# A change to a kernel

A Trainium2 kernel in raw Bass. Each change is traced through the code before it is run; then its result is given, and at the end why.

## The inputs

From the reference program:

~~~python
D_MODEL = 1024
BATCH = 1
SEQ = 512
DEPTH = 2
CHUNK = 64
N_EVEN = (DEPTH + 1) // 2
N_ODD = DEPTH // 2
LRU_WIDTH = 512
LRU_BLOCKS = 8
LRU_BLOCK = LRU_WIDTH // LRU_BLOCKS
LRU_CONV = 4
LRU_C = 8.0
SB_HEADS = 8
SB_HEAD_DIM = 64
SB_WIDTH = SB_HEADS * SB_HEAD_DIM
SB_QBLOCK = 128
EVEN_IN = 2 * LRU_WIDTH + 3 * SB_WIDTH
EVEN_MIX = LRU_WIDTH + SB_WIDTH
SW_HEADS = 16
SW_KV_HEADS = 4
SW_GROUPS = SW_HEADS // SW_KV_HEADS
SW_HEAD_DIM = 64
SW_WINDOW = 128
SW_WINDOW_CHUNKS = SW_WINDOW // CHUNK
ODD_IN = (SW_HEADS + 2 * SW_KV_HEADS) * SW_HEAD_DIM
ROPE_THETA = 10000.0
D_FF = 2816
FFN_CONV = 3
RMS_EPS = 1e-6
kernel_name = "hybrid_rglru_stickbreak_swa_convffn"
~~~

The reference program's inputs, by name, type and shape:

~~~text
x: float32 [1, 512, 1024]
positions: int32 [1, 512]
even_w_in: float32 [1, 1024, 2560]
even_conv_w: float32 [1, 4, 512]
even_conv_b: float32 [1, 512]
lru_w_a: float32 [1, 8, 64, 64]
lru_b_a: float32 [1, 8, 64]
lru_w_x: float32 [1, 8, 64, 64]
lru_b_x: float32 [1, 8, 64]
lru_lambda: float32 [1, 512]
even_w_out: float32 [1, 1024, 1024]
odd_w_qkv: float32 [1, 1024, 1536]
odd_sinks: float32 [1, 16]
odd_w_o: float32 [1, 1024, 1024]
ffn_w_up: float32 [2, 1024, 5632]
ffn_conv_w: float32 [2, 3, 5632]
ffn_conv_b: float32 [2, 5632]
ffn_w_down: float32 [2, 2816, 1024]
norm_mix_pre: float32 [2, 1024]
norm_mix_post: float32 [2, 1024]
norm_ffn_pre: float32 [2, 1024]
norm_ffn_post: float32 [2, 1024]
~~~

## The kernel

This version passes the check below. Parts that the changes do not touch are left out, as marked.

~~~python
from contextlib import ExitStack
import numpy as np
import concourse.bass as bass
from concourse import mybir
F32 = mybir.dt.float32
F32R = mybir.dt.float32r
BF16 = mybir.dt.bfloat16
I32 = mybir.dt.int32
ALU = mybir.AluOpType
ACT = mybir.ActivationFunctionType
AX = mybir.AxisListType
P = 128
T = 512
D = 1024
DT = D // P
TT = T // P
LRU = 512
LT = LRU // P
HD = 64
# ... lines 20 to 22 left out
FT = F // P
# ... lines 24 to 32 left out
WIDE_K = [(0, 4), (4, 8), (8, 12), (12, 16), (16, 20), (20, FT)]
WIDE_TAIL = 4
N_IN, N_OUT, N_UP, N_DOWN, N_QKV = 10, 4, FT, 4 * len(DOWN_K), 6
U_IN = 0
U_OUT = [N_IN, 0]
U_UP = [U_OUT[0] + N_OUT, 0]
U_DOWN = [U_UP[0] + N_UP, 0]
U_QKV = U_DOWN[0] + N_DOWN
U_OUT[1] = U_QKV + N_QKV
U_UP[1] = U_OUT[1] + N_OUT
U_DOWN[1] = U_UP[1] + N_UP
N_UNITS = U_DOWN[1] + N_DOWN
G_SHIFT = N_DOWN - 4
HALF = T // 2
# ... lines 47 to 51 left out
def group_of(u):
    shift = 0
    for layer in range(2):
        if u >= U_DOWN[layer] + N_DOWN:
            shift += G_SHIFT
        elif u >= U_DOWN[layer]:
            return U_DOWN[layer] - shift + (u - U_DOWN[layer]) // len(DOWN_K)
# ... lines 59 to 68 left out
def post_squares(bi):
    return 8 * bi
def post_sums(bi):
    return (0, 12, 12 + 8)[bi]
def last_square(bi, h):
    return 6 + h if bi == 1 else 4 + 3 * h
# ... lines 75 to 82 left out
def dmas_of(u):
    for layer in range(2):
        if U_UP[layer] <= u < U_DOWN[layer]:
# ... lines 86 to 95 left out
def build(nc, io, out):
# ... lines 97 to 133 left out
    narrow = place("narrow", [P, 10, 8], F32)
# ... lines 135 to 144 left out
    sumsq = place("sumsq", [P, T], F32)
# ... lines 146 to 157 left out
    sq = [at(f"sq{b}", [P, T], F32, tmp0 + (0, 2, 3)[b] * T * 4) for b in range(3)]
# ... lines 159 to 176 left out
    kT = [inbig("kT0", [P, T], F32), sumsq] + [at(f"kT{2 + i}", [P, T], F32, tmp0 + (2 + i) * T * 4) for i in range(2)]
# ... lines 178 to 190 left out
    warm = at("warm", [P, HALF], F32, big0)
# ... lines 192 to 206 left out
    ang, turns, angc = (at(n, [P, T], F32, big0 + (24 + i) * T * 4) for i, n in enumerate(("ang", "turns", "angc")))
    for layer in range(2):
# ... lines 209 to 212 left out
    for slots, t in ((w_lo, hx_lo), (w_raw, hx_lo_f32)):
        for u in (U_LAST_OUT, U_OUT_END):
            assert OWN_SLOT.index(u) == len(slots) - RING
            slots.append(t[:, :, HALF:T].rearrange("p k (b n) -> p k b n", b=2))
# ... lines 217 to 235 left out
    m_tok = at("m_tok", [P, TT, D], F32, m_at)
    x_tok = at("x_tok", [P, TT, D], F32, m_at + TT * D * 4)
    last_gain = at("last_gain", [P, D], F32, tables_at)
    ps = es.enter_context(nc.psum_tensor("ps", [P, 8 * T], F32))
    def bank(b, n=1):
# ... lines 241 to 244 left out
    def wide_bank(half, t):
        g = group_of(U_DOWN[1])
        if half == 0:
            return bank((group_banks(g), group_banks(g) + 1, 6, 7)[t])
        return bank((group_banks(g + 2), group_banks(g + 2) + 1, turn_bank(0), turn_bank(1))[t])
    def turn_bank(i):
        return group_banks(group_of(U_DOWN[1]) + 1) + i % 2
    def tokens_of(h):
        return slice(HALF * h, HALF * h + HALF)
# ... lines 254 to 285 left out
    w_hi_done, w_lo_done, unit_done, group_evac = (sem(n) for n in (
        "w_hi_done", "w_lo_done", "unit_done", "group_evac"))
# ... lines 288 to 294 left out
    psq_done, psum_done, pms_mm, pstd_done, prcol_done, pdiag_done, pbc_mm = (sem(n) for n in (
        "psq_done", "psum_done", "pms_mm", "pstd_done", "prcol_done", "pdiag_done", "pbc_mm"))
    ahalf_mm, ahalf_evac = sem("ahalf_mm"), sem("ahalf_evac")
    psq_last = sem("psq_last")
# ... lines 299 to 316 left out
    last_gain_in, xtok_mm, xtok_copied, mtok_mm, mtok_sq, mtok_done = (sem(n) for n in (
        "last_gain_in", "xtok_mm", "xtok_copied", "mtok_mm", "mtok_sq", "mtok_done"))
    tok_sum, tok_std, tok_rms, out_done, stored = (sem(n) for n in ("tok_sum", "tok_std", "tok_rms", "out_done", "stored"))
    PHASES = [U_IN, U_OUT[0], U_UP[0], U_DOWN[0], U_QKV, U_OUT[1], U_UP[1], U_DOWN[1]]
# ... lines 321 to 334 left out
    def y_tokens(t, s):
        kv, hf = s // 2, s % 2
        return t[:, 2 * kv:2 * kv + 2, HALF * hf:HALF * hf + HALF].rearrange("p g (c t) -> p g c t", t=CHUNK)
# ... lines 338 to 342 left out
    def first_piece(n):
        return n % 2, slice(2 * (n // 2), 2 * (n // 2) + 2)
# ... lines 345 to 352 left out
    def _(sp_):
        def slot_free(u, i=None, per=0):
            if i is not None:
                sp_.wait_ge(unit_done, i * per + (u - RING + 1))
            elif slot_before(u) >= 0:
                sp_.wait_ge(unit_done, slot_before(u) + 1)
# ... lines 359 to 361 left out
        def cols(w, c0, n=2 * P):
            c = slice(c0, c0 + n) if isinstance(c0, int) else bass.ds(c0, n)
# ... lines 364 to 366 left out
        def load_cols(u, w, c0):
            slot_free(u)
            load(u, cols(w, c0), whole(slot(u)))
# ... lines 370 to 373 left out
        for q in range(4):
            sp_.dma_start(x_in[:, :, 256 * q:256 * q + 256], xv[:, :, 256 * q:256 * q + 256]).then_inc(x_loaded[q], 16)
            for n in (2 * q, 2 * q + 1):
                u, ks = first_piece(n)
                sp_.dma_start(w_raw[u][:, ks].rearrange("p k b n -> p k (b n)"),
                              cols(w_in, order[u])[:, ks]).then_inc(first_in[n], 16)
# ... lines 380 to 391 left out
        for layer in range(2):
# ... lines 393 to 401 left out
        for g, name in enumerate(("lru_w_a", "lru_w_x")):
# ... lines 403 to 413 left out
        for layer in range(2):
            if layer == 1:
# ... lines 416 to 421 left out
                for j, c0 in enumerate((D, 0, D + KV * HD, 256)):
# ... lines 423 to 437 left out
                sp_.wait_ge(unit_done, U_QKV + N_QKV)
                load_cols(U_LAST_OUT, io["odd_w_o"][0], 768)
                sp_.wait_ge(rope_done, 12)
                sp_.dma_start(last_gain[:], io["norm_ffn_post"][1:2, :].broadcast_to([P, D])).then_inc(last_gain_in, 16)
            if layer == 0:
                for j in range(N_OUT):
                    if U_OUT[0] + j == U_OUT_END:
                        sp_.wait_ge(unit_done, N_IN)
                    load_cols(U_OUT[0] + j, io["even_w_out"][0], 256 * j)
            w_up = io["ffn_w_up"][layer]
            def load_up(u, j, i=None):
                slot_free(u, i, RING)
                for b in range(2):
                    load(u, cols(w_up, j * P + F * b, P), w_raw[slot(u)][:, :, b, :])
            if layer == 0:
                sp_.wait_ge(av_mm, PAIRS)
            else:
                sp_.wait_ge(o_mm, SW_STEPS)
            for j in range(4):
                load_up(U_UP[layer] + j, j)
            with sp_.Fori(0, 6) as i:
                for j in range(RING):
                    load_up(U_UP[layer] + 4 + j, i * RING + (4 + j), i)
            w_down = io["ffn_w_down"][layer]
            if layer == 1:
                for half in range(2):
                    for c, (k0, k1) in enumerate(WIDE_K):
                        u = U_DOWN[1] + len(WIDE_K) * half + c
                        slot_free(u)
                        src = w_down[k0 * P:k1 * P, T * half:T * half + T].rearrange("(k p) n -> p k n", p=P)
                        load(u, src, wide(w_raw[slot(u)])[:, 0:k1 - k0])
                continue
            with sp_.Fori(0, 4) as i:
                for c, (k0, k1) in enumerate(DOWN_K):
                    u = U_DOWN[layer] + c
                    slot_free(u, i, RING)
                    src = w_down[k0 * P:k1 * P, bass.ds(i * 256, 256)].rearrange("(k p) n -> p k n", p=P)
                    load(u, src, whole(slot(u), k1 - k0))
        for t in range(TT):
            for h in range(2):
                half = slice(h * D // 2, (h + 1) * D // 2)
                sp_.wait_ge(out_done, 2 * t + h + 1)
                sp_.dma_start(out[0, P * t:P * t + P, half], m_tok[:, t, half]).then_inc(stored, 16)
        sp_.wait_ge(stored, 16 * 2 * TT)
    @block.gpsimd
    def _(pool):
        def pre_norm(p):
            for i in range(1, DT):
                pool.wait_ge(sq_done, DT * p + i + 1)
                if i == 1:
                    if p:
                        pool.wait_ge(pms_mm, 2 * p)
                    ins = pool.tensor_tensor(sumsq[:], sq[0][:], sq[1][:], ALU.add)
                else:
                    pool.wait_ge(sum_done, pre_sums(p) + i - 1)
                    ins = pool.tensor_tensor(sumsq[:], sumsq[:], sq[i % 2][:], ALU.add)
                ins.then_inc(sum_done, 1)
        def whole_sums(bi, n):
            for i in range(1, n):
                pool.wait_ge(psq_done, post_squares(bi) + i + 1)
                if i == 1:
                    pool.wait_ge(ms_mm, bi + 1)
                    ins = pool.tensor_tensor(sumsq[:], sq[0][:], sq[1][:], ALU.add)
                else:
                    pool.wait_ge(psum_done, post_sums(bi) + i - 1)
                    ins = pool.tensor_tensor(sumsq[:], sumsq[:], sq[i % 3][:], ALU.add)
                ins.then_inc(psum_done, 1)
        def half_sums(bi, h):
            for j in range(2):
                q = 2 + 3 * h + j
                pool.wait_ge(psq_done, post_squares(bi) + q + 1)
                for b in range(2):
                    pool.wait_ge(psum_done, post_sums(bi) + 1 + 6 * h + 2 * j + b)
                    pool.tensor_tensor(sumsq[:, tokens_of(h)], sumsq[:, tokens_of(h)], sq[q % 3][:, tokens_of(b)], ALU.add).then_inc(psum_done, 1)
        def last_sum(bi, h):
            q = last_square(bi, h)
            pool.wait_ge(psq_done, post_squares(bi) + q + 1)
            pool.wait_ge(psum_done, post_sums(bi) + (5 + 2 * h if bi == 1 else 5 + 6 * h))
            pool.tensor_tensor(sumsq[:, tokens_of(h)], sumsq[:, tokens_of(h)], sq[q % 3][:, 0:HALF], ALU.add).then_inc(psum_done, 1)
            if h == 0:
                pool.wait_ge(psq_last, 2 * bi + 1)
                pool.wait_ge(psum_done, post_sums(bi) + 6)
                pool.tensor_tensor(sumsq[:, 0:HALF], sumsq[:, 0:HALF], sq[q % 3][:, HALF:T], ALU.add).then_inc(psum_done, 1)
        pre_norm(0)
        whole_sums(0, 2)
        half_sums(0, 0)
        last_sum(0, 0)
        half_sums(0, 1)
        last_sum(0, 1)
        pre_norm(1)
        whole_sums(1, 6)
        last_sum(1, 0)
        last_sum(1, 1)
        pre_norm(2)
        whole_sums(2, 2)
        half_sums(2, 0)
        last_sum(2, 0)
        half_sums(2, 1)
        last_sum(2, 1)
        pre_norm(3)
    @block.scalar
    def _(act):
        def split_hi(u, k=UK, i=None, per=RING, cnt=0):
            s = slot(u)
            at_ = loaded_at(u)
            act.wait_ge(w_loaded[s], at_ if i is None else i * cnt + at_)
            act.activation(w_hi[s][:, 0:k], w_raw[s][:, 0:k], ACT.Copy).then_inc(w_hi_done, 1)
        def square(p, i, src):
            if i >= 2:
                act.wait_ge(sum_done, pre_sums(p) + max(1, i - 2))
            elif p:
                act.wait_ge(pms_mm, 2 * p)
            act.activation(sq[i % 2][:], src, ACT.Square).then_inc(sq_done, 1)
        def root(p):
            act.wait_ge(ms_mm, p + 1)
            act.activation(std[:], bank(7)[:, 0:TT], ACT.Sqrt, scale=1.0 / D, bias=eps).then_inc(std_done, 1)
        def post_square(bi, q, src):
            if q < 3:
                act.wait_ge(ms_mm, bi + 1)
            elif bi == 1:
                act.wait_ge(psum_done, post_sums(bi) + max(1, q - 3))
            elif q == 7:
                act.wait_ge(psum_done, post_sums(bi) + 7)
            else:
                act.wait_ge(psum_done, post_sums(bi) + {3: 1, 4: 1, 5: 3, 6: 5}[q])
            if q in (last_square(bi, 0), last_square(bi, 1)):
                act.activation(sq[q % 3][:, 0:HALF], src[:, 0:HALF], ACT.Square).then_inc(psq_done, 1)
                act.activation(sq[q % 3][:, HALF:T], src[:, HALF:T], ACT.Square).then_inc(psq_last, 1)
                return
            act.activation(sq[q % 3][:], src, ACT.Square).then_inc(psq_done, 1)
        def post_root(bi, h):
            act.wait_ge(pms_mm, 2 * bi + h + 1)
            act.activation(std[:, 2 * h:2 * h + 2], bank(7)[:, 2 * h:2 * h + 2], ACT.Sqrt, scale=1.0 / D, bias=eps).then_inc(pstd_done, 1)
        eps = narrow[:, 9, 0:1]
        def first_split_hi(n):
            u, ks = first_piece(n)
            act.wait_ge(first_in[n], 16)
            act.activation(w_hi[u][:, ks], w_raw[u][:, ks], ACT.Copy).then_inc(piece_signal(n, first_hi, w_hi_done), 1)
        act.dma_start(vrow[0:16, 0, :], io["norm_mix_pre"].rearrange("l (i c) -> (l i) c", c=P)).then_inc(pregain_in, 16)
        act.preload_act_table_set("sqrt_and_others")
        for i in range(2):
            first_split_hi(i)
            if i == 0:
                act.wait_ge(vec_done, 1)
            act.wait_ge(xt_mm, i + 1)
            act.activation(hx_hi[:, i, :], bank(6 + i), ACT.Identity, scale=gain(0, 0, i)).then_inc(hx_hi_done, 1)
        for i in range(2, DT):
            if i % 2 == 0:
                first_split_hi(i)
            act.wait_ge(xt_copied, i - 1)
            square(0, i - 2, x[:, i - 2, :])
            act.wait_ge(xt_copied, i + 1)
            act.activation(hx_hi[:, i, :], x[:, i, :], ACT.Identity, scale=gain(0, 0, i)).then_inc(hx_hi_done, 1)
            if i % 2 == 0:
                first_split_hi(i + 1)
        for i in (DT - 2, DT - 1):
            square(0, i, x[:, i, :])
        split_hi(2)
        root(0)
        act.wait_ge(setup_v, 1)
        act.activation(narrow[:, 1, 0:LT], narrow[:, 0, 0:LT], ACT.Exp, scale=-1.0).then_inc(setup_a, 1)
        def sines():
            act.wait_ge(setup_v, 3)
            act.activation(sin_t[:], ang[:], ACT.Sin).then_inc(setup_a, 1)
            act.activation(cos_t[:], angc[:], ACT.Sin).then_inc(setup_a, 1)
        def z_of(h):
            return bank(sb_set(h), 3)[:, 0:SPAN]
        def sb_softplus(h):
            act.wait_ge(z_mm, h // 2 + 1)
            if h >= 2:
                act.wait_ge(cum_mm, h - 1)
            t = sp[h % 2]
            act.activation(t[:], z_of(h), ACT.Abs).then_inc(abs_done, 1)
            act.wait_ge(abs_done, h + 1)
            act.activation(t[:], t[:], ACT.Exp, scale=-1.0).then_inc(exp_done, 1)
            act.wait_ge(exp_done, h + 1)
            act.activation(t[:], t[:], ACT.Ln, bias=1.0).then_inc(ln_done, 1)
        def sb_hi(h):
            act.wait_ge(sp_done, h + 1)
            if h >= 2:
# ... lines 618 to 632 left out
        def lru_gates():
            for t in range(LT):
                for b, (dst, bias) in enumerate(((lru_r, V_BA), (lru_i, V_BX))):
# ... lines 636 to 692 left out
        def whole_squares(bi, i, u):
            for b in range(2):
                if b == 0:
                    act.wait_ge(m_first, full_tiles(bi) + i + 1)
                else:
                    act.wait_ge(unit_done, u + 1)
                post_square(bi, 2 * i + b, bank(group_banks(group_of(u)) + b))
        def half_square(bi, h, j, u):
            if h == 0:
                act.wait_ge(ahalf_mm, a_halves(bi) + j + 1)
            else:
                act.wait_ge(unit_done, u + 1)
            post_square(bi, 6 + h if bi == 1 else 2 + 3 * h + j, out_half_bank(u, h))
        def half_out(bi, h, j, u):
            i = 3 if bi == 1 else 1 + j
            half_square(bi, h, j, u)
            act.activation(m[:, 2 * i:2 * i + 2, tokens_of(h)], halves(out_half_bank(u, h)),
                           ACT.Copy).then_inc(group_evac if h else ahalf_evac, 1)
        def raw(i):
            u = ROPE_UNITS[i]
            act.wait_ge(unit_done, u + 1)
# ... lines 714 to 718 left out
        def boundary(bi, which, layer, last, splits):
            def hi(h, i):
                act.wait_ge(x_new, 2 * DT * bi + DT * h + i + 1)
                act.activation(hx_hi[:, i, tokens_of(h)], x[:, i, tokens_of(h)], ACT.Identity,
# ... lines 723 to 725 left out
            for j, v in enumerate(last):
# ... lines 727 to 753 left out
        def ffn_up(layer, j, u, i=None):
# ... lines 755 to 771 left out
        def token_squares(half, t):
            if half == 0 and t == TT - 1:
                act.wait_ge(unit_done, U_DOWN[1] + len(WIDE_K))
            else:
                act.wait_ge(mtok_mm, (TT - 1) * half + t + 1)
            if TT * half + t >= 2:
                act.wait_ge(mtok_sq, TT * half + t - 1)
            act.activation(sq[t % 2][:], wide_bank(half, t), ACT.Square, accum_out=narrow[:, t, half:half + 1]).then_inc(mtok_sq, 1)
        def last_down():
            n = len(WIDE_K)
            for half in range(2):
                for c in range(n):
                    v = U_DOWN[1] + n * half + c + 2
                    if v < N_UNITS:
                        k0, k1 = WIDE_K[(c + 2) % n]
# ... lines 787 to 794 left out
                for t in range(TT):
                    token_squares(half, t)
                    if half == 1:
                        act.wait_ge(tok_sum, t + 1)
                        act.activation(std[:, t:t + 1], narrow[:, t, 4:5], ACT.Sqrt, scale=1.0 / D, bias=eps).then_inc(tok_std, 1)
        def ffn(layer):
# ... lines 801 to 810 left out
            for mp in range(4):
                for c in range(3):
                    u = U_DOWN[0] + 3 * mp + c
                    v = u + 2
                    if v < U_DOWN[0] + N_DOWN:
# ... lines 816 to 826 left out
        act.wait_ge(unit_done, U_V + 1)
# ... lines 828 to 833 left out
        def sw_exp(s):
# ... lines 835 to 839 left out
            for e in range(8):
                kw = sw_kw(s, e % 4)
                act.activation(prob[s % 2][:, e, 0:kw], bk[:, e, 0:kw], ACT.Exp, bias=narrow[:, o, e:e + 1],
                               accum_out=narrow[:, o + 1, e:e + 1]).then_inc(p_done, 1)
            act.wait_ge(sinkm_done, s + 1)
            act.activation(narrow[:, o + 2, 0:8], narrow[:, o + 3, 0:8], ACT.Exp).then_inc(ex_done, 1)
# ... lines 846 to 874 left out
    def _(dve):
# ... lines 876 to 885 left out
        def split_columns(u):
            s = slot(u)
            dve.wait_ge(w_hi_done, u + 1)
            for b, done in enumerate((up_first, w_lo_done)):
# ... lines 890 to 909 left out
        dve.memset(narrow[:, 9, 0:1], EPS)
# ... lines 911 to 945 left out
        dve.scalar_tensor_tensor(out=narrow[:, 0, 0:LT], in0=lam, scalar=-1.0, in1=lam, op0=ALU.mult, op1=ALU.max).then_inc(setup_v, 1)
# ... lines 947 to 955 left out
        def rotary_angles():
# ... lines 957 to 964 left out
            step(dve.tensor_scalar(turns[:], ang[:], float(1 / (2 * np.pi)), magic, ALU.mult, ALU.add))
            step(dve.tensor_scalar(turns[:], turns[:], -magic, None, ALU.add))
            for c in (c1, c2, c3):
                step(dve.scalar_tensor_tensor(out=ang[:], in0=turns[:], scalar=-c, in1=ang[:], op0=ALU.mult, op1=ALU.add))
            step(dve.tensor_scalar(turns[:], ang[:], float(np.pi / 2), -2 * float(np.pi), ALU.is_gt, ALU.mult))
            step(dve.scalar_tensor_tensor(out=angc[:], in0=ang[:], scalar=float(np.pi / 2), in1=turns[:], op0=ALU.add, op1=ALU.add))
            step(dve.tensor_scalar(ang[:], ang[:], pi, -pi, ALU.min, ALU.max))
            dve.tensor_scalar(angc[:], angc[:], pi, -pi, ALU.min, ALU.max).then_inc(setup_v, 1)
        def softplus_lambda():
            e, s, s2, q = (narrow[:, r, 0:LT] for r in (1, 2, 3, 4))
            dve.wait_ge(setup_a, 1)
            step(dve.tensor_scalar(s, e, 2.0, None, ALU.add))
# ... lines 977 to 980 left out
            for k in (15, 13, 11, 9, 7, 5, 3):
                step(dve.scalar_tensor_tensor(out=q, in0=q, scalar=1.0 / k, in1=s2, op0=ALU.add, op1=ALU.mult))
            step(dve.scalar_tensor_tensor(out=q, in0=q, scalar=1.0, in1=s, op0=ALU.add, op1=ALU.mult))
            step(dve.tensor_scalar(s, vec[:, V_LAM:V_LAM + LT], -1.0, 0.0, ALU.mult, ALU.max))
            step(dve.scalar_tensor_tensor(out=q, in0=q, scalar=2.0, in1=s, op0=ALU.mult, op1=ALU.add))
# ... lines 986 to 997 left out
        def sb_softplus(h):
            dve.wait_ge(ln_done, h + 1)
            t = sp[h % 2]
            dve.scalar_tensor_tensor(out=t[:], in0=z_of(h), scalar=0.0, in1=t[:], op0=ALU.max, op1=ALU.add).then_inc(sp_done, 1)
# ... lines 1002 to 1005 left out
        def sb_tail(h):
            t = sp[h % 2]
            dve.wait_ge(sp_done, h + 1)
            dve.tensor_tensor(tail[h][:, 0:2 * P], t[:, T + P:T + TAIL], t[:, 2 * P:T], ALU.add).then_inc(tail_sum, 1)
            dve.wait_ge(tail_sum, h + 1)
            dve.tensor_tensor(tail[h][:, 2 * P:TAIL], t[:, 2 * T + P:SPAN], tail[h][:, P:2 * P], ALU.add).then_inc(tail_done, 1)
# ... lines 1012 to 1017 left out
        def half_done(n):
            if n % 2:
                dve.wait_ge(unit_done, n // 2 + 1)
# ... lines 1021 to 1039 left out
        def taps(t):
            dve.wait_ge(xc_center, t + 1)
            for s in range(1, 4):
                if s > 1:
                    dve.wait_ge(xc_tap, 3 * t + s - 1)
                dve.scalar_tensor_tensor(out=xc[:, t, s:], in0=(ug, uv)[t % 2][:, 0:T - s], scalar=col(V_CONV + 4 * (3 - s) + t),
                                         in1=xc[:, t, s:], op0=ALU.mult, op1=ALU.add).then_inc(xc_tap, 1)
# ... lines 1047 to 1052 left out
                evac_q(n, 2 * (u == 5) + b)
            elif u in (1, 6):
                evac_k(n, 2 * (u == 6) + b)
            elif u in (2, 7):
                evac_v(n, 256 * (u == 7))
            elif u in (3, 4):
                evac_xr(n, 2 * (u - 3) + b)
            else:
                evac_gr(n, 2 * (u - 8) + b)
        dve.wait_ge(rbc_done, 1)
        for n in range(4):
            evac(n)
        softplus_lambda()
        split_lo(3)
        evac(4)
        split_lo(4)
        evac(5)
        for p in range(PAIRS):
            sb_softplus(2 * p)
            sb_tail(2 * p)
            evac(6 + 4 * p)
            sb_softplus(2 * p + 1)
            sb_lo(2 * p)
            sb_tail_lo(2 * p)
            sb_tail(2 * p + 1)
            sb_lo(2 * p + 1)
            sb_tail_lo(2 * p + 1)
            evac(7 + 4 * p)
            if p == 0:
                taps(0)
                taps(1)
                split_lo(5)
                split_lo(6)
                evac(8)
                sb_out(0)
                taps(2)
                evac(9)
                taps(3)
            if p == 1:
                split_lo(7)
                split_lo(8)
                evac(12)
                sb_out(1)
                evac(13)
                dve.wait_ge(gate_act, 2 * LT)
                dve.tensor_tensor(lru_i[:], lru_i[:], xc[:], ALU.mult).then_inc(lru_dve, 1)
            if p == 2:
                dve.wait_ge(lru_act, 2 * LT)
                dve.wait_ge(lru_dve, 1)
                dve.tensor_tensor(xc[:], lru_a[:], lru_a[:], ALU.mult).then_inc(lru_dve, 1)
                dve.wait_ge(lru_dve, 2)
                dve.scalar_tensor_tensor(out=lru_th[:], in0=xc[:], scalar=1.0, in1=lru_th[:], op0=ALU.add, op1=ALU.mult).then_inc(lru_dve, 1)
                split_lo(9)
                dve.wait_ge(lru_act, 2 * LT + 1)
                dve.tensor_tensor(lru_i[:], lru_i[:], lru_th[:], ALU.mult).then_inc(lru_dve, 1)
                dve.wait_ge(lru_dve, 4)
                evac(16)
                sb_out(2)
                split_lo(10)
                evac(17)
                for t in range(LT):
                    dve.tensor_tensor_scan(out=xc[:, t, :], data0=lru_a[:, t, :], data1=lru_i[:, t, :], initial=0.0,
                                           op0=ALU.mult, op1=ALU.add).then_inc(lru_dve, 1)
        split_lo(11)
        dve.wait_ge(lru_dve, 4 + LT)
        for t in (0, 2):
            dve.wait_ge(lru_act, 2 * LT + 2 + t // 2)
            dve.tensor_tensor(xc[:, t:t + 2], xc[:, t:t + 2], gr[:, t:t + 2], ALU.mult).then_inc(lru_dve, 1)
        for t in (0, 2):
            dve.wait_ge(ya_hi_done, t // 2 + 1)
            dve.tensor_tensor(ya_lo[:, t:t + 2], xc[:, t:t + 2], ya_hi[:, t:t + 2], ALU.subtract).then_inc(ya_ready, 1)
        sb_out(3)
        split_lo(12)
        split_lo(U_OUT_END)
        dve.wait_ge(av_mm, PAIRS)
        dve.wait_ge(cum_mm, SB_HEADS)
        rotary_angles()
        rotary_signs()
        def m_copy(bi, i, u):
            for b in range(2):
                dve.wait_ge(psq_done, post_squares(bi) + 2 * i + b + 1)
                ins = dve.tensor_copy(m[:, 2 * i + b, :], bank(group_banks(group_of(u)) + b))
            ins.then_inc(group_evac, 1)
        def out_projection(layer):
            u = U_OUT[layer]
            m_copy(2 * layer, 0, u)
            split_lo(u + 4)
        def boundary(bi, post, pre, last, splits):
            def normed(h, i):
                j = i // 2 - (4 - len(last))
                if i % 2 == 0 and j >= 0:
                    if h == 0:
                        dve.wait_ge(ahalf_evac, a_halves(bi) + j + 1)
                    else:
                        dve.wait_ge(group_evac, evacuated(group_of(last[j])))
                if i:
                    dve.wait_ge(x_new, 2 * DT * bi + DT * h + i)
                dve.scalar_tensor_tensor(out=bank(6 + h)[:, HALF:T], in0=m[:, i, tokens_of(h)], scalar=gain(*post, i),
                                         in1=bank(6 + h)[:, 0:HALF], op0=ALU.mult, op1=ALU.mult).then_inc(post_t, 1)
            def add(h, i):
                dve.wait_ge(post_t, 2 * DT * bi + DT * h + i + 1)
                dve.tensor_tensor(x[:, i, tokens_of(h)], x[:, i, tokens_of(h)], bank(6 + h)[:, HALF:T], ALU.add).then_inc(x_new, 1)
            def lo(h, i):
                dve.wait_ge(hx_hi_done, DT + 2 * DT * bi + DT * h + i + 1)
                dve.scalar_tensor_tensor(out=hx_lo[:, i, tokens_of(h)], in0=x[:, i, tokens_of(h)], scalar=gain(*pre, i),
                                         in1=hx_hi[:, i, tokens_of(h)], op0=ALU.mult, op1=ALU.subtract).then_inc(hx_ready, 1)
            post_inverse(bi, 0)
            for h in range(2):
                dve.wait_ge(pbc_mm, 2 * bi + h + 1)
                for i in range(2):
                    normed(h, i)
                    add(h, i)
                for i in range(DT):
                    lo(h, i)
                    if i == 5 and h == 0 and bi == 1:
                        split_lo(splits[0])
                    if i + 2 < DT:
                        normed(h, i + 2)
                        add(h, i + 2)
                if h == 0 and bi == 1:
                    split_lo_part(splits[1], 0, UK // 2)
                    post_inverse(bi, 1)
                    split_lo_part(splits[1], UK // 2, UK)
                elif h == 0:
                    split_lo(splits[0])
                    post_inverse(bi, 1)
                    split_lo(splits[1])
            split_lo(splits[2])
            inverse_rms(bi + 1)
            spread(bi + 1)
            dve.wait_ge(rbc_done, bi + 2)
        def ffn_up(layer, j, u, i=None):
            f = FT * layer + j
            g = group_of(u)
            b0 = group_banks(g)
            dve.wait_ge(unit_done, u + 1 if i is None else i * RING + (u + 1))
            if i is not None or j or layer:
                dve.wait_ge(tapped, 4 * f)
            dve.tensor_tensor(halves(ug[:]), out_tile(u, b0, 0), halves(rbc[:]), ALU.mult).then_inc(scaled, 1)
            dve.tensor_tensor(halves(uv[:]), out_tile(u, b0, 1), halves(rbc[:]), ALU.mult).then_inc(group_evac, 1)
            for s in (1, 2):
                for b, (src, dst) in enumerate(((ug, cg), (uv, cv))):
                    if s == 1:
                        dve.wait_ge(center, 2 * f + b + 1)
                    else:
                        dve.wait_ge(tapped, 4 * f + b + 1)
                    dve.scalar_tensor_tensor(out=dst[:, s:], in0=src[:, 0:T - s], scalar=col(ffn_vec(layer, 2 - s, j + FT * b)),
                                             in1=dst[:, s:], op0=ALU.mult, op1=ALU.add).then_inc(tapped, 1)
            v = split_at(layer, u)
            if i is None and j == 3:
                split_columns(v)
            elif v is not None:
                split_lo(v, i=i)
            dve.wait_ge(gelu_done, f + 1)
            dve.wait_ge(tapped, 4 * f + 4)
            dve.tensor_tensor(cv[:], cg[:], cv[:], ALU.mult).then_inc(prod_done, 1)
            dve.wait_ge(g_hi_done, f + 1)
            dve.tensor_tensor(tile_(g_lo, j), cv[:], tile_(g_hi, j), ALU.subtract).then_inc(g_ready, 1)
        def token_gains(half, t):
            if half == t == 0:
                dve.wait_ge(last_gain_in, 16)
            dve.wait_ge(mtok_sq, TT * half + t + 1)
            if half == 1:
                dve.tensor_tensor(narrow[:, t, 4:5], narrow[:, t, 0:1], narrow[:, t, 1:2], ALU.add).then_inc(tok_sum, 1)
            cols = slice(T * half, T * half + T)
            dve.tensor_tensor(m_tok[:, t, cols], wide_bank(half, t), last_gain[:, cols], ALU.mult).then_inc(mtok_done, 1)
            if half == 0:
                return
            dve.wait_ge(tok_std, t + 1)
            dve.reciprocal(rcol[:, t:t + 1], std[:, t:t + 1]).then_inc(tok_rms, 1)
            dve.wait_ge(tok_rms, t + 1)
            dve.wait_ge(mtok_done, TT + t + 1)
            dve.wait_ge(xtok_copied, DT)
            for h in range(2):
                part = slice(h * D // 2, (h + 1) * D // 2)
                dve.scalar_tensor_tensor(out=m_tok[:, t, part], in0=m_tok[:, t, part], scalar=rcol[:, t:t + 1],
                                         in1=x_tok[:, t, part], op0=ALU.mult, op1=ALU.add).then_inc(out_done, 1)
        def last_down():
            n = len(WIDE_K)
            for half in range(2):
                for c in range(n):
                    v = U_DOWN[1] + n * half + c + 2
                    if v < N_UNITS:
                        k0, k1 = WIDE_K[(c + 2) % n]
                        split_lo(v, 2 * (k1 - k0))
                for t in range(TT):
                    token_gains(half, t)
        def ffn(layer):
            for j in range(6):
                ffn_up(layer, j, U_UP[layer] + j)
            with dve.Fori(0, 4) as i:
                for j in range(RING):
                    ffn_up(layer, i * RING + (6 + j), U_UP[layer] + 6 + j, i)
            for j in range(18, FT):
                ffn_up(layer, j, U_UP[layer] + j)
            if layer == 1:
                last_down()
                return
            for mp in range(4):
                for c in range(3):
                    u = U_DOWN[0] + 3 * mp + c
                    v = u + 2
                    if v < U_DOWN[0] + N_DOWN:
                        k0, k1 = DOWN_K[(3 * mp + c + 2) % 3]
                        split_lo(v, k1 - k0)
                    if c == 2 and mp < 3:
                        m_copy(1, mp, u)
        out_projection(0)
        boundary(0, (1, 0), (2, 0), [U_OUT[0] + j for j in (1, 2, 3)], [U_UP[0] + j for j in (1, 2, 3)])
        ffn(0)
        boundary(1, (3, 0), (0, 1), [U_QKV - 1], [U_QKV + j for j in range(3)])
        def rope_finish(i):
            u = ROPE_UNITS[i]
            r, sw = rp[i % 2], rsw[i % 2]
            for b in range(2):
                src = out_tile(u, group_banks(group_of(u)), b)
                dve.wait_ge(rope_sw[i % 2][b], 64 * (i // 2 + 1))
                if i == 0:
                    ins = dve.tensor_tensor(halves(r[b][:]), src, halves(cos_t[:]), ALU.mult)
                else:
                    ins = dve.scalar_tensor_tensor(out=halves(r[b][:]), in0=src, scalar=SCALE, in1=halves(cos_t[:]),
                                                   op0=ALU.mult, op1=ALU.mult)
                ins.then_inc(rope_cos, 1)
                dve.tensor_tensor(sw[b][:], sw[b][:], sin_t[:], ALU.mult).then_inc(rope_mul, 1)
            for b in range(2):
                dve.wait_ge(rope_cos, 2 * i + b + 1)
                dve.wait_ge(rope_mul, 2 * i + b + 1)
                if i == 0:
                    for h in range(2):
                        hh = slice(HD * h, HD * h + HD)
                        dve.tensor_tensor(kk[hh, 2 * b + h, :], r[b][hh, :], sw[b][hh, :], ALU.add).then_inc(rope_done, 1)
                else:
                    chunks = [t[b][:].rearrange("p (c t) -> p c t", t=CHUNK) for t in (r, sw)]
                    dve.tensor_tensor(qr[:, i - 1, :, b, :], chunks[0], chunks[1], ALU.add).then_inc(rope_done, 1)
        def sink_of(t, s):
            return by_head(t[:])[:, :, s // 2:s // 2 + 1].broadcast_to([P, 2, 4])
        def sw_max(s):
            o = 4 * (s % 2)
            top = by_head(narrow[:, o, 0:8])
            dve.wait_ge(s_mm, s + 1)
            if s >= 2:
                dve.wait_ge(ex_done, s - 1)
            bk = bank(S_BANKS, 2).rearrange("p (h c k) -> p h c k", h=2, c=4)
            if s % 2 == 0:
                dve.tensor_reduce(top[:, :, 0], bk[:, :, 0, 0:HD], AX.X, ALU.max)
                dve.tensor_reduce(top[:, :, 1:4], bk[:, :, 1:4, :], AX.X, ALU.max).then_inc(smax_done, 1)
            else:
                dve.tensor_reduce(top, bk, AX.X, ALU.max).then_inc(smax_done, 1)
            dve.wait_ge(smax_done, s + 1)
            dve.scalar_tensor_tensor(out=top, in0=top, scalar=-1.0, in1=sink_of(nsink, s), op0=ALU.mult, op1=ALU.min).then_inc(negm_done, 1)
            dve.wait_ge(negm_done, s + 1)
            dve.tensor_tensor(by_head(narrow[:, o + 3, 0:8]), sink_of(sink, s), top, ALU.add).then_inc(sinkm_done, 1)
        def sw_norm(s):
            o = 4 * (s % 2)
            dve.wait_ge(ex_done, s + 1)
            dve.tensor_tensor(narrow[:, o + 1, 0:8], narrow[:, o + 1, 0:8], narrow[:, o + 2, 0:8], ALU.add).then_inc(sw_step, 1)
            dve.wait_ge(sw_step, 2 * s + 1)
            dve.reciprocal(narrow[:, o + 1, 0:8], narrow[:, o + 1, 0:8]).then_inc(sw_step, 1)
            dve.wait_ge(sw_step, 2 * s + 2)
            r = narrow[:, o + 1, 0:8]
# ... lines 1313 to 1349 left out
    def _(pe):
# ... lines 1351 to 1380 left out
        def tokens(u, b0, hooks):
            s = slot(u)
            for t in range(TT):
                dst = ps[:, T * b0 + 256 * t:T * b0 + 256 * t + 256]
                tt = slice(P * t, P * t + P)
# ... lines 1386 to 1394 left out
        def mean_square(p):
# ... lines 1396 to 1398 left out
            for t in range(TT):
                last = pe.matmul(bank(7)[:, t:t + 1], sumsq[:, P * t:P * t + P], ones[:, 0:1], start=t == 0, stop=t == TT - 1)
            last.then_inc(ms_mm, 1)
        def post_mean_square(bi, h):
# ... lines 1403 to 1406 left out
            pe.wait_ge(psum_done, post_sums(bi) + (7 + h if bi == 1 else 7 + 5 * h))
            if h:
                pe.wait_ge(psq_last, 2 * bi + 2)
            q = last_square(bi, h)
            for t in (2 * h, 2 * h + 1):
                c = P * (t - 2 * h)
                srcs = (sumsq[:, P * t:P * t + P], sq[q % 3][:, HALF + c:HALF + c + P])[0:h + 1]
                for i, src in enumerate(srcs):
                    last = pe.matmul(bank(7)[:, t:t + 1], src, ones[:, 0:1], start=i == 0 and t == 2 * h, stop=i == h and t == 2 * h + 1)
            last.then_inc(pms_mm, 1)
        def post_spread(bi, h):
# ... lines 1418 to 1422 left out
            pe.matmul(bank(6 + h)[:, 0:HALF], ones, diag[:, 2 * h:2 * h + 2, :].rearrange("p t c -> p (t c)"),
# ... lines 1424 to 1446 left out
        def first_two(ready, fill):
            first_step(fill)
            for k in range(1, UK):
# ... lines 1450 to 1452 left out
                for u in range(2):
# ... lines 1454 to 1459 left out
                    if k == UK - 1:
                        last.then_inc(unit_done, 1)
        def unit(u, src, i=None, hooks=None):
# ... lines 1463 to 1465 left out
            columns(u, range(UK), src, group_banks(g), signal_first=src is y, hooks=hooks).then_inc(unit_done, 1)
        def keep_warm(n):
            for _ in range(n):
                pe.matmul(bank(4)[:, 0:HALF], warm[:, 0:P], warm[:], start=True, stop=True)
# ... lines 1470 to 1481 left out
        def turn_vectors():
# ... lines 1483 to 1485 left out
            for r, n in enumerate([V_ROWS0] + [4 * FT] * 4):
# ... lines 1487 to 1503 left out
        def half(n, between=None):
# ... lines 1505 to 1511 left out
            if u in (2, 7):
                for t in (2 * b, 2 * b + 1):
                    tt = slice(P * t, P * t + P)
# ... lines 1515 to 1519 left out
            else:
                for k in range(UK):
                    last = three(dst, *weights(u, k, b), hx_hi[:, k, :], hx_lo[:, k, :], k == 0, k == UK - 1)
                    if k == UK - 1:
                        last.then_inc(unit_done if b else half_mm, 1)
# ... lines 1525 to 1527 left out
            last.then_inc(unit_done if b else half_mm, 1)
        def sb_z(p):
# ... lines 1530 to 1534 left out
            for j, q in [(j, j + n) for n in range(TT) for j in range(TT - n)]:
                for e in range(2):
                    rows = slice(HD * e, HD * e + HD)
# ... lines 1538 to 1571 left out
        def lru_gate(t):
# ... lines 1573 to 1578 left out
            for g, src in enumerate((xc, xc_sw)):
                for a in range(2):
                    rows = slice(HD * (a if g == 0 else 1 - a), HD * (a if g == 0 else 1 - a) + HD)
                    cols = slice(HD * a, HD * a + HD)
                    last = pe.matmul(gate_bank(2 * t + g)[cols, :], gate_w[rows, g, t, cols], src[rows, t, :], start=True, stop=True)
# ... lines 1584 to 1592 left out
        def out_whole(layer, ks, first=False, end=False):
# ... lines 1594 to 1600 left out
            if end:
                last.then_inc(unit_done, 1)
        def out_half(layer, j, h, k, first, last):
            u = U_OUT[layer] + j
            hi, lo = mixer_out(layer, k)
            for b in range(2):
                dst = out_half_bank(u, h)[:, tokens_of(b)]
                ins = three(dst, *weights(u, k, b), hi[:, tokens_of(h)], lo[:, tokens_of(h)], first and b == 0, last and b == 1)
            return ins
        def down_half(u, h, k, k0):
            for b in range(2):
                dst = bank(group_banks(group_of(u)) + h)[:, tokens_of(b)]
                ins = three(dst, *weights(u, k - k0, b), g_hi[:, k, tokens_of(h)], g_lo[:, k, tokens_of(h)],
                            k == 0 and b == 0, k == FT - 1 and b == 1)
            return ins
        def first_half(u, h, k):
            for b in range(2):
                dst = bank(group_banks(group_of(u)) + h)[:, tokens_of(b)]
                ins = three(dst, *weights(u, k, b), hx_hi[:, k, tokens_of(h)], hx_lo[:, k, tokens_of(h)], k == 0 and b == 0,
# ... lines 1620 to 1656 left out
        def out_halves(layer):
            bi = 2 * layer
            for h in range(2):
                step = 0
                for j in (1, 2, 3):
# ... lines 1662 to 1677 left out
                    last.then_inc(unit_done if h else ahalf_mm, 1)
        def down_halves():
            for h in range(2):
                for c, (k0, k1) in enumerate(DOWN_K):
                    u = U_DOWN[0] + 9 + c
# ... lines 1683 to 1692 left out
                    if h:
                        last.then_inc(unit_done, 1)
                if h == 0:
                    last.then_inc(ahalf_mm, 1)
        def first_units(bi, u):
# ... lines 1698 to 1709 left out
            for k in range(UK):
                pe.wait_ge(hx_ready, 2 * DT + 2 * DT * bi + k + 1)
                for j in range(2):
                    last = first_half(u + j, 1, k)
                    if k == UK - 1:
                        last.then_inc(unit_done, 1)
            if bi == 1:
                banks_free(group_of(u + 2))
                unit_ready(u + 2)
                tokens(u + 2, group_banks(group_of(u + 2)),
                       {(0, 2): lambda: mean_square(2), (1, 4): lambda: spread(2)}).then_inc(unit_done, 1)
            else:
                unit(u + 2, hx, hooks={(0, 1): lambda: mean_square(bi + 1), (0, 6): lambda: spread(bi + 1)})
        def ffn(layer, bi):
# ... lines 1724 to 1729 left out
            columns(u0 + 5, range(UK), hx, group_banks(group_of(u0 + 5)),
                    hooks={(1, 0): lambda: unit_ready(u0 + 5)}).then_inc(unit_done, 1)
# ... lines 1732 to 1740 left out
            g_up = group_of(U_DOWN[0])
            for mp in range(3):
                b0 = group_banks(g_up + mp)
                banks_free(g_up + mp)
                for c, (k0, k1) in enumerate(DOWN_K):
                    u = U_DOWN[0] + 3 * mp + c
                    unit_ready(u)
                    pe.wait_ge(g_ready, k1)
                    columns(u, range(k1 - k0), gg, b0, k_last=FT - 1, koff=k0, signal_first=c == 2).then_inc(unit_done, 1)
        def wide_part(half, t, c):
            u = U_DOWN[1] + len(WIDE_K) * half + c
            k0, k1 = WIDE_K[c]
            r_hi, r_lo = wide(w_hi[slot(u)]), wide(w_lo[slot(u)])
            for k in range(k0, k1):
                last = three(wide_bank(half, t), g_hi[:, k, P * t:P * t + P], g_lo[:, k, P * t:P * t + P],
# ... lines 1756 to 1764 left out
        def last_down():
            g_end = group_of(U_DOWN[1])
            n = len(WIDE_K)
            banks_free(g_end)
            for c in range(n):
                unit_ready(U_DOWN[1] + c)
                pe.wait_ge(g_ready, FT + WIDE_K[c][1])
                for t in range(TT):
                    last = wide_part(0, t, c)
                    if c == n - 1 and t < TT - 1:
                        last.then_inc(mtok_mm, 1)
                last.then_inc(unit_done, 1)
# ... lines 1777 to 1782 left out
            for c in range(WIDE_TAIL):
                unit_ready(U_DOWN[1] + n + c)
                for t in range(TT):
                    last = wide_part(1, t, c)
                last.then_inc(unit_done, 1)
            for c in range(WIDE_TAIL, n):
                unit_ready(U_DOWN[1] + n + c)
            for t in range(TT):
                for c in range(WIDE_TAIL, n):
                    last = wide_part(1, t, c)
                last.then_inc(mtok_mm, 1)
        def sw_scores(s):
# ... lines 1795 to 1801 left out
            for c in range(4):
                kw = sw_kw(s, c)
                k0 = max(CHUNK * (4 * hf + c - 1), 0)
                for h in range(2):
                    rows = slice(HD * h, HD * h + HD)
# ... lines 1807 to 1921 left out
    half = HD // 2
# ... lines 1923 to 1938 left out
~~~

## The check

Each version is built for the chip and then run in the instruction-level simulator with its race detector on. The run must end, and the outputs must be finite and agree with the reference within bounds. A version can fail by a data race, a semaphore race, a deadlock, NaN or inf, wrong values, a read of memory that it has not written, or a refusal by the build. The simulator fills memory that was never written with NaN and refuses most reads of bytes that still belong to an earlier tile.

## Change 1, to the kernel above

~~~diff
--- before.py
+++ after.py
@@ -1211,13 +1211,16 @@
         def token_gains(half, t):
             if half == t == 0:
                 dve.wait_ge(last_gain_in, 16)
+            cols = slice(T * half, T * half + T)
+            if half == 0 and t == TT - 1:
+                dve.wait_ge(unit_done, U_DOWN[1] + len(WIDE_K))
+            else:
+                dve.wait_ge(mtok_mm, (TT - 1) * half + t + 1)
+            dve.tensor_tensor(m_tok[:, t, cols], wide_bank(half, t), last_gain[:, cols], ALU.mult).then_inc(mtok_done, 1)
             dve.wait_ge(mtok_sq, TT * half + t + 1)
-            if half == 1:
-                dve.tensor_tensor(narrow[:, t, 4:5], narrow[:, t, 0:1], narrow[:, t, 1:2], ALU.add).then_inc(tok_sum, 1)
-            cols = slice(T * half, T * half + T)
-            dve.tensor_tensor(m_tok[:, t, cols], wide_bank(half, t), last_gain[:, cols], ALU.mult).then_inc(mtok_done, 1)
             if half == 0:
                 return
+            dve.tensor_tensor(narrow[:, t, 4:5], narrow[:, t, 0:1], narrow[:, t, 1:2], ALU.add).then_inc(tok_sum, 1)
             dve.wait_ge(tok_std, t + 1)
             dve.reciprocal(rcol[:, t:t + 1], std[:, t:t + 1]).then_inc(tok_rms, 1)
             dve.wait_ge(tok_rms, t + 1)
~~~

### Trace

1. The diff has one hunk, in the Vector `token_gains(half, t)`.
   - `cols` is computed earlier.
   - A new wait is added: `unit_done >= U_DOWN[1] + len(WIDE_K)` for half 0, t 3, otherwise `mtok_mm >= 3*half + t + 1`.
   - The `m_tok` multiply, which reads PSUM `wide_bank(half, t)` and `last_gain` and increments `mtok_done`, moves above `dve.wait_ge(mtok_sq, TT * half + t + 1)`.
   - The `narrow[:, t, 4:5]` add moves below the half 0 return. No shape changes.

2. Do the new wait values match the producer? PE in half 0 increments `mtok_mm` at c = 5 for t = 0, 1, 2, giving 1, 2, 3. For t = 3 the last `wide_part` takes `unit_done`. That is the sixth unit of the phase, so the count is U_DOWN[1] + 6. In half 1 the tiles give 4, 5, 6, 7. The Vector side waits for 1, 2, 3, unit_done, then 4, 5, 6, 7. These agree, and each wait follows the final matmul into its bank, so the PE write to Vector read edge is present.

3. Are the statistics still ordered? Scalar writes `narrow[:, t, half:half + 1]` with `accum_out` and increments `mtok_sq` to 4*half + t + 1. For half 1, t 0, Vector waits for 5 and then adds columns 0 and 1. For t 3 it waits for 8. Scalar keeps the counts in order by waiting `mtok_sq >= TT * half + t - 1` and by its in-order queue. The add increments `tok_sum`, Scalar's root waits `tok_sum >= t + 1`, and Vector then waits `tok_std`. The multiply never depends on any of these, so no cycle is formed.

4. Is `m_tok` complete before the final in-place op? `dve.wait_ge(mtok_done, TT + t + 1)` remains. The multiply increments reach 4 after half 0 and 5 at half 1, t 0. The same wait covers half 0's columns, as completion on Vector is in order. The first gain read still follows `last_gain_in >= 16`. The operands are one PSUM tensor and one SBUF tensor into SBUF, as before, hence legal.

5. Which accesses did the old `mtok_sq` wait separate? Scalar's `token_squares` reads the same PSUM bank: `act.activation(sq[t % 2][:], wide_bank(half, t), ACT.Square, ...)`. Its start condition for half 0, t 0 is `mtok_mm >= 1`. The new Vector multiply also starts on `mtok_mm >= 1`, and reads all 512 fp32 columns of all 128 partitions of that bank, `group_banks(g)`. Nothing makes Scalar wait for `mtok_done` on the printed lines, and Vector now waits for `mtok_sq` only after issuing the multiply.

6. A middle trip, half 0, t 2: bank 6. Scalar needs `mtok_mm >= 3` and `mtok_sq >= 1`. Vector needs `mtok_mm >= 3`, plus `mtok_sq >= 2` from the previous call. After tile 1's square, Scalar can start tile 2's square and Vector tile 2's multiply together. The last trip, half 1, t 3: both wait for `mtok_mm >= 7`. Vector's earlier waits cover only squares up to t 2, so again no edge orders the two reads.

7. Does a read against a read matter? In an ordinary memory it would not, and the values would be the same. The Trainium skill's PSUM page says two different engines touching one bank and quadrant at once raise `PSUM_COLLISION`, names ScalarE read with VectorE read explicitly, and reports wrong data for colliding readers. So this pair is a bank conflict in all four quadrants. The printed `m_copy` also keeps the two apart, with `dve.wait_ge(psq_done, post_squares(bi) + 2 * i + b + 1)` before its bank read.

8. Is bank reuse affected? Half 0 uses the banks of g plus 6 and 7. Half 1 uses those of g + 2 and the turn banks. The lines between the halves on PE (1777 to 1782) and `group_banks` are left out, so whether a `mtok_done` wait there once stood for Scalar's read too is not decidable. The finding does not need it.

9. Weighing: semaphore counts, statistics and operands hold. The fault met first is the unordered Scalar and Vector reads of `wide_bank(0, 0)`, both released by the same matmul increment and so likely to overlap. The forecast is a PSUM bank conflict, reported as a data race. The remaining doubt is whether the detector counts two reads of one bank. If it does not, the values would come out right.

Verdict before the run: it fails with a data race (chance of passing: 22 in 100).

### Result

The version failed with a data race.

~~~text
PsumBankConflict: PSUM bank conflict (core 0): DVE READ(ps) and the earlier Activation READ(ps) both use PSUM bank 4, partitions 0-31, and nothing orders them: the earlier instruction is Activation instruction #612 and engine DVE is only synchronized with Activation instructions through #611.
Prior Instruction I-1973 : ACT Activation wait:S[mtok_mm]>=1 out=[dt.float32@sq0_84_set:[[512, 128], [1, 512]], dt.float32@narrow_68_set:[[80, 128], [1, 1]]] in=[dt.float32@ps_set+2048:[[4096, 128], [1, 512]], 0, 1, 0] func=ActivationFunctionType.Square  update:S[mtok_sq]++1
Current Instruction I-3843 : DVE TensorTensor wait:S[mtok_mm]>=1 out=[dt.float32@m_tok_170_set:[[4096, 128], [1, 512]]] in=[dt.float32@ps_set+2048:[[4096, 128], [1, 512]], dt.float32@last_gain_172_set:[[1024, 128], [1, 512]]] op=AluOpType.mult  update:S[mtok_done]++1
~~~

## Trying a fix

Step 5 found it: DVE I-3843 is the moved multiply, Activation I-1973 the square, both waiting `mtok_mm >= 1` and reading bank 4, `wide_bank(0, 0)`. Instruction #612 lies past DVE's #611. Every tile needs an edge; making the square wait on `mtok_done` keeps the multiply first.

~~~diff
--- before.py
+++ after.py
@@ -775,4 +775,5 @@
             else:
                 act.wait_ge(mtok_mm, (TT - 1) * half + t + 1)
+            act.wait_ge(mtok_done, TT * half + t + 1)
             if TT * half + t >= 2:
                 act.wait_ge(mtok_sq, TT * half + t - 1)
~~~

Each square now starts after the multiply of its tile, at counts 1 to 8, which closes all eight bank pairs. No printed cycle appears: a multiply needs only its matmul and squares or roots of earlier tiles. The remaining risk is in left-out lines: Vector now writes `m_tok` without first learning of Scalar's progress, so an earlier occupant of those bytes could surface. That seems unlikely, as PE's counts carry most of that ordering. Chance of passing: 87 in 100.

The patched version passed the check.

The pass confirms that multiply before square, in all eight tiles, cures the conflict without a cycle; the patched version was not run on a chip. It gives up the overlap of each square with its own multiply, which was the fault itself. "needs only its matmul and squares or roots" is false: `last_gain_in`, `xtok_copied` and the `split_lo` calls also come first. "without first learning of Scalar's progress" is too strong for every tile: the message puts Vector level with Scalar through #611, the instruction before the first square, and each later multiply stands behind the `mtok_sq` wait for the square of the tile before. Only the tile's own square is not yet known. "PE's counts carry most" guessed at left-out lines.

## Why change 1 failed

The deciding rule comes from the message and from the Trainium skill's PSUM page: two engines on one bank and quadrant must be ordered, two reads included. Before the change `dve.wait_ge(mtok_sq, TT * half + t + 1)` stood before the multiply, so the square's completion ordered the pair. Both reads are released by one increment, so a chip would likely be harmed (not run).

The trace in hindsight. Steps 5 and 7 decided it, and both hold. One clause of step 3 is too strong: in half 1 the multiply of tile t + 1 stands behind the `tok_std` wait of tile t in Vector's queue, so it does depend on the statistics of the tile before. Its conclusion that no cycle is formed holds, since no root waits for a later multiply. The result settles step 9's doubt, because the checker does count two reads. Step 8 rested on left-out lines and rightly carried no weight. The later tiles of step 6 follow from the code; the failing run stopped at the first pair, and in the patched version every tile is ordered.

To carry over. When a change replaces a wait on another engine's reader by a wait on the PSUM producer, check whether that reader uses the same bank and quadrant: two reads by different engines need an order too.
